# A change to a kernel

A Trainium2 kernel in Tile. Each change is traced through the code before it is run; then its result is given, and at the end why.

## The inputs

From the reference program:

~~~python
D_MODEL = 1024
BATCH = 1
SEQ = 256
DEPTH = 2
DEC_BATCH = 8
DEC_SEQ = 1
PAST_LEN = 256
PAGE_SIZE = 128
HEAD_DIM = 64
MIX_WIDTH = D_MODEL
A_HEADS = (MIX_WIDTH // 2) // HEAD_DIM
A_WIDTH = A_HEADS * HEAD_DIM
B_WIDTH = MIX_WIDTH - A_WIDTH
B_GROUPS = 4
B_GROUP_DIM = B_WIDTH // B_GROUPS
CHUNK = 128
MOBA_BLOCK = 256
MOBA_TOPK = 3
ROPE_THETA = 500000.0
ROPE_DIMS = HEAD_DIM // 4
C_HEADS = (MIX_WIDTH // 2) // HEAD_DIM
C_WIDTH = C_HEADS * HEAD_DIM
D_WIDTH = MIX_WIDTH - C_WIDTH
POOL_WINDOWS = (2, 4, 8, 16)
POOL_GROUPS = len(POOL_WINDOWS)
POOL_GROUP_DIM = D_WIDTH // POOL_GROUPS
POOL_STATE = max(POOL_WINDOWS) - 1
Q_BLOCK = 128
D_FF = ((8 * D_MODEL // 3 + 255) // 256) * 256
CONV_W = 3
EPS = 1e-6
kernel_name = "moba_gmlp_stickbreaking_pool_convffn_step"
~~~

The reference program's inputs, by name, type and shape:

~~~text
x_prompt: float32 [1, 256, 1024]
x_sample: float32 [8, 1, 1024]
cache_l0_kv: float32 [20, 128, 2, 8, 64]
cache_l1_kv: float32 [20, 128, 2, 8, 64]
page_table: int32 [8, 2]
state_l1_pool: float32 [8, 15, 512]
state_ffn_conv: float32 [2, 8, 2, 2816]
l0_norm: float32 [1024]
l0_w_in: float32 [1024, 2560]
l0_sgu_gain: float32 [512]
l0_sgu_w: float32 [4, 128, 128]
l0_sgu_b: float32 [4, 128]
l0_w_out: float32 [1024, 1024]
l1_norm: float32 [1024]
l1_w_in: float32 [1024, 2048]
l1_pool_w: float32 [4, 128, 128]
l1_pool_scale: float32 [512]
l1_w_out: float32 [1024, 1024]
ffn_norm: float32 [2, 1024]
ffn_w_gate: float32 [2, 1024, 2816]
ffn_w_up: float32 [2, 1024, 2816]
ffn_conv_w: float32 [2, 3, 2816]
ffn_conv_b: float32 [2, 2816]
ffn_w_down: float32 [2, 2816, 1024]
final_norm: float32 [1024]
~~~

## The kernel

This version passes the check below. Parts that the changes do not touch are left out, as marked.

~~~python
from contextlib import ExitStack
import numpy as np
import concourse.bass as bass
import concourse.tile as tile
from concourse import mybir
from concourse._compat import with_exitstack
F32 = mybir.dt.float32
F32R = mybir.dt.float32r
BF16 = mybir.dt.bfloat16
I32 = mybir.dt.int32
AF = mybir.ActivationFunctionType
ALU = mybir.AluOpType
AX = mybir.AxisListType
PSUM = bass.MemoryType.PSUM
P = 128
D = 1024
KD = D // P
SEQ = 256
NS = 8
T = SEQ + NS
HD = 64
NH = 8
PAST = 256
PAGE = 128
NPG = PAST // PAGE
NPHYS = 20
SPE = 4
DFF = 2816
NF = DFF // P
EPS = 1e-6
MMB = 4
KQ = 5
WARM = 18
TW = 272
TF = 80
TG = ((0, TF), (TF, T))
YD = ((0, 0, 4, 4), (0, 4, 8, 8), (1, 2, 4, 4), (1, 0, 2, 0), (1, 4, 6, 6), (1, 6, 8, 7))
NEG = -1e30
SCALE = HD ** -0.5
POOLW = (2, 4, 8, 16)
NST = 15
def _split_order(ms, ks, group):
    half = len(ks) // 2
    out = []
    head, rest = ms[:group], ms[group:]
    for part in (ks[:half], ks[half:]):
        for m in head:
            out += [(m, k) for k in part]
    for m in rest:
        out += [(m, k) for k in ks]
    return out
OPEN = (KD - 2) * NF + 14
def _phases():
# ... lines 54 to 63 left out
    ph = []
    for l, ins in enumerate((in0, in1)):
        ph.append((f"in{l}", _split_order(ins, k8, 4) if l else q0 + [(m, k) for m in in0[4:] for k in k8]))
        ph.append((f"out{l}", _split_order(m8, kb, 4)))
        ph.append((f"ff{l}", _split_order(ff, k8, 4)))
        dn = [(m, k) for m in m8 for k in kd[m[1] % 2]]
        if l:
            dn.insert(OPEN, dn.pop((KD - 1) * NF))
        ph.append((f"dn{l}", dn))
    return ph
_PHASES = _phases()
_NB = sum(len(o) for _, o in _PHASES)
AHEAD = _NB - KD * NF + OPEN
C8 = 6
_CHUNKS = [8] * C8 + [16] * ((_NB - 8 * C8) // 16)
assert sum(_CHUNKS) == _NB
_COLS = {"in0": {"q": 0, "k": 4, "v": 8, "bu": 12, "bv": 16}, "in1": {"q": 0, "k": 4, "v": 8, "u": 12}}
def _pack_weights(w_in0, w_out0, w_in1, w_out1, gate, up, down):
    def blocks(w):
        kt, mt = w.shape[0] // P, w.shape[1] // P
        return w.reshape(kt, P, mt, P).transpose(2, 0, 1, 3).reshape(mt * kt, P, P), kt
# ... lines 85 to 109 left out
_FIRST = [((0, 2), (0, 1)), ((2, 4), (1, 1)), ((4, 8), (1, 2)), ((8, 12), (2, 3)), ((12, 16), (3, 4)), ((0, 0), (4, 5)), ((0, 0), (5, 8))]
def _first_cols(i):
    (b, e), (m, n) = _FIRST[i]
    return (KD if i == 0 else 0), (e - b) * P, (n - m) * T
def _pack_first(gain, x, chunks):
    w = np.concatenate([c.reshape(P, -1) for c in chunks[:2]], 1)
    rows = []
    for i, ((b, e), (m, n)) in enumerate(_FIRST):
        rows.append(np.concatenate(([gain] if i == 0 else []) + [w[:, b * P:e * P], x[:, m:n].reshape(P, -1)], 1).reshape(-1))
    return np.concatenate(rows)
_VEC = {}
def _vec_layout():
    o = 0
    for n, w in (("n1", 8), ("f0", 8), ("f1", 8), ("fin", 8), ("sg", 4), ("ps", 4),
                 ("cw", 2 * 3 * NF), ("cb", 2 * NF), ("w00", 4), ("b00", 4)):
        _VEC[n] = (o, w)
        o += w
    return o
_NVEC = _vec_layout()
_CST = {}
def _consts():
    f = np.float32
    parts = []
    def add(name, a):
        full = np.zeros((P, a.shape[1]), f)
        full[: a.shape[0]] = a
        _CST[name] = (sum(x.shape[1] for x in parts), a.shape[1])
        parts.append(full)
# ... lines 138 to 142 left out
    C, S = np.ones((P, T), f), np.zeros((P, T), f)
# ... lines 144 to 148 left out
    _EDGE = np.zeros((P, 384), f)
    _EDGE[r[1:], r[1:]], _EDGE[r, 2 * P + r] = 1, 1
    _ROPE = np.ascontiguousarray(np.concatenate([C, S], 1))
# ... lines 152 to 158 left out
    add("icnt", np.concatenate([np.tile((f(1) / np.minimum(np.arange(16) + 1, w).astype(f))[None, :], (P, 1)) for w in POOLW], 1))
    return np.ascontiguousarray(np.concatenate(parts, 1))
_CST_ARR = _consts()
_INS = [
# ... lines 163 to 167 left out
_OUTS = [
# ... lines 169 to 173 left out
def tile_decoder_step(ctx: ExitStack, tc: tile.TileContext, a):
# ... lines 175 to 179 left out
        def keep(i):
            return tc.keep_in_program_order(i) if fixed[0] else i
        def matmul(self, *x, **k):
            return self.keep(nc.tensor.matmul(*x, **k))
        def transpose(self, *x, **k):
            return self.keep(nc.tensor.transpose(*x, **k))
    pe = TensorE()
    con = ctx.enter_context(tc.tile_pool(name="con", bufs=1))
    rawp = ctx.enter_context(tc.tile_pool(name="rawp", bufs=3))
    wsp = ctx.enter_context(tc.tile_pool(name="wsp", bufs=4))
    up = ctx.enter_context(tc.tile_pool(name="up", bufs=27))
    pp = ctx.enter_context(tc.tile_pool(name="pp", bufs=6))
    sm = ctx.enter_context(tc.tile_pool(name="sm", bufs=3))
    drp = ctx.enter_context(tc.tile_pool(name="drp", bufs=1, space=bass.MemoryType.DRAM))
    psm = ctx.enter_context(tc.tile_pool(name="psm", bufs=MMB, space=PSUM))
    psa = ctx.enter_context(tc.tile_pool(name="psa", bufs=8 - MMB, space=PSUM))
    def f4(name, shape=(P, 4, T), dt=F32):
        return up.tile(list(shape), dt, tag="u", name=name)
    def mv(name):
        return [f4(f"{name}_{x}", (P, 4, TW), F32R) for x in "hl"]
    def hl(tiles, k):
        return tiles[k // 4][0][:, k % 4, :T], tiles[k // 4][1][:, k % 4, :T]
    def at(name):
        return psa.tile([P, 512], F32, tag="at", name=name)
    X = con.tile([P, KD, T], F32, name="X")
    VEC = con.tile([P, _NVEC], F32, name="VEC")
    CST = con.tile([P, _CST_ARR.shape[1]], F32, name="CST")
    PT = con.tile([1, NS * NPG], I32, name="PT")
    con.tile([P, 24], F32, name="room")
    CSTATE = con.tile([P, 2, 2, NF, NS], F32, name="CSTATE")
    C0 = con.tile([P, 2, NF, NS], F32, name="C0")
    PALL = con.tile([P, 4, NS, 16], F32, name="PALL")
    def mmb(name):
        return psm.tile([P, 512], F32, tag="mm", name=name)
    def vec(n):
        o, w = _VEC[n]
        return VEC[:, o:o + w]
    def cst(n):
        o, w = _CST[n]
        return CST[:, o:o + w]
# ... lines 220 to 226 left out
    NT = _NB // 8
    raws, splits = {}, {}
    issued = [None]
    def late(dst, src):
        issued[0] = tc.keep_in_program_order(nc.sync.dma_start(dst, src))
    def behind(i, j):
        tc.add_manual_dep(i.ins, j.ins.name, mybir.DependencyInfo(mybir.DependencyClass.NoSync, mybir.DependencyReason.DATA), reason="order")
    def wtiles(tt):
        return [wsp.tile([P, 8 * P], F32R, tag=f"w{x}", name=f"w{x}{tt}") for x in "hl"]
    def raw(ci):
        if ci not in raws:
            n = _CHUNKS[ci] * P
            r = f4(f"raw{ci}", (P, n)) if ci < C8 else rawp.tile([P, n], F32, tag="raw", name=f"raw{ci}")
            o = (coff[ci] - 16) * P * P
            raws[ci] = r
            src = a["w"][o:o + P * n].rearrange("(p f) -> p f", p=P)
            for e in range(0, n, n // 2 if ci == 2 else n):
                d = slice(e, e + (n // 2 if ci == 2 else n))
                late(r[:, d], src[:, d])
        return raws[ci]
    LOOK, ahead = 3, {}
    pos = [0]
    def split(t):
        for tt in range(len(splits), min(t + (2 if t in (3, 20, 21, 108) else LOOK), NT - 1) + 1):
            ci = chunk_of[tt]
            for c in range(ci, min(ci + 3, len(_CHUNKS))):
                raw(c)
            o = (tt * 8 - coff[ci]) * P
            src = raws[ci][:, o:o + 8 * P]
            h, l = splits[tt] = wtiles(tt)
            for i, j in zip((s.activation(h, src, AF.Copy), v.tensor_tensor(l, src, h.bitcast(F32), ALU.subtract)), ahead.pop(tt, ())):
                behind(i, j)
        return splits[t]
# ... lines 260 to 263 left out
    def within(i, j):
        for f in inner.pop((i, j), ()):
            f()
    def run(order, rhs, evac, hooks=None):
        hooks = sorted((hooks or {}).items())
        n = 0
        seen, left, ps = {}, {}, {}
        for m, k in order:
            left[m] = left.get(m, 0) + 1
        for m, k in order:
            i = pos[0]
            pos[0] += 1
            h, l = split(i // 8)
            c = (i % 8) * P
            if m not in ps:
                ps[m] = opened[m] = at(f"mm{i}") if i in spare else psm.tile([P, 512], F32, tag="mm", name=f"mm{i}")
                first = True
            else:
                first = False
            left[m] -= 1
            o = ps[m][:, :T]
            xh, xl = rhs(m, k)
            free = i >= AHEAD and m == ("o", KD - 1)
            pe.matmul(o, h[:, c:c + P], xh, start=first, stop=False, skip_group_check=free)
            if i < 4 * KD:
                four.append((o, h[:, c:c + P], l[:, c:c + P], xh, xl, m if left[m] == 0 else None))
                if len(four) == 4:
                    if i == 3:
                        turns = ((2, 0), (2, 1), (4, 0), (4, 1), (4, 2), (4, 3), (2, 2), (2, 3))
                    else:
                        turns = [(x, f) for x in ((4, 2) if i // 4 in (KQ - 1, KQ + 1, KQ + 2) else (2, 4)) for f in range(4)]
                    for j, (x, f) in enumerate(turns):
                        b, wh, wl, xh, xl, d = four[f]
                        pe.matmul(b, wl if x == 2 else wh, xh if x == 2 else xl, start=False, stop=d is not None and j > 3)
                    for b, _, _, _, _, d in four:
                        if d is not None:
                            evac(d, b)
                    four.clear()
            else:
                within(i, 0)
                pe.matmul(o, h[:, c:c + P], xl, start=False, stop=False, skip_group_check=free)
                within(i, 1)
                pe.matmul(o, l[:, c:c + P], xh, start=False, stop=left[m] == 0, skip_group_check=free)
                if left[m] == 0:
                    evac(m, o)
            n += 1
            while hooks and n >= round(8 * (hooks[0][0] + 1)):
                for f in hooks.pop(0)[1]:
                    f()
    orders = dict(_PHASES)
    regs = []
    def page_regs(n):
        i = len(regs)
        loads, vals = nc.values_load_multi_w_load_instructions(PT[0:1, i:i + n], [mybir.EngineType.SP], min_val=0, max_val=NPHYS - 1)
        for x in loads:
            behind(x, issued[0])
        regs.extend(vals)
    CS = f4("ropecs", (P, 2, T))
# ... lines 322 to 345 left out
    GAIN = first[0][0]
# ... lines 347 to 353 left out
    ones = con.tile([P, P], F32, name="ones")
    v.memset(ones, 1.0)
    onesr = con.tile([P, P], F32R, name="onesr")
    g.tensor_copy(onesr, ones)
    epst = con.tile([P, 1], F32, name="epst")
    v.memset(epst, EPS)
    def operand_tile(dst, m, src, gain, pin=False):
        h, l = dst[0][:, m % 4, :T], dst[1][:, m % 4, :T]
        i = s.activation(h, src, AF.Copy, scale=gain)
        j = v.scalar_tensor_tensor(l, src, gain, h.bitcast(F32), ALU.mult, ALU.subtract)
        if pin:
            tc.keep_in_program_order(i)
            tc.keep_in_program_order(j)
    class Norm:
        def __init__(self, name, two=False):
            self.name, self.two, self.last = name, two, []
            self.acc = None
            self.seeded = False
        def seed(self, x):
            self.acc, self.seeded = x, True
        def add(self, m, src=None):
            q = sm.tile([P, T], F32, tag="sq", name=f"sq_{self.name}{m}")
# ... lines 376 to 382 left out
            elif m == (0 if self.seeded else 1):
                n = sm.tile([P, T], F32, tag="acc", name=f"acc_{self.name}", bufs=2)
# ... lines 385 to 388 left out
        def finish(self, pin=False, cut=False, inv=False):
            if not cut:
                return rstd_of([self.acc] + self.last, 1.0 / D, self.name, pin, eps=not self.seeded)
            return rstd_of(cut_sum(self.acc, self.name), 1.0 / D, self.name, pin, w=onesr, inv=inv)
    cast = [None]
    def cut_sum(x, name, e=g, pin=False):
        if name in ("f0", "n1", "f1"):
            h, l = [pp.tile([P, 384], F32R, tag="p", name=f"acc{c}_{name}")[:, o:o + T] for c, o in (("h", 24), ("l", 16))]
        else:
            h, l = [sm.tile([P, T], F32R, tag="rz", name=f"acc{c}_{name}", bufs=4) for c in "hl"]
        cast[0] = s.activation(h, x, AF.Copy)
        if pin:
            tc.keep_in_program_order(cast[0])
            return [h, l], lambda: tc.keep_in_program_order(v.tensor_tensor(l, x, h.bitcast(F32), ALU.subtract))
        e.tensor_tensor(l, x, h.bitcast(F32), ALU.subtract)
        return [h, l]
    def rstd_of(parts, scale, name, pin=False, bank=None, w=None, inv=False, eps=True):
        p = (bank or at)(f"ns_{name}")
        for i, x in enumerate(parts):
            mm = pe.matmul(p[:, :T], ones if w is None else w, x, start=i == 0, stop=i == len(parts) - 1)
            if pin:
                tc.keep_in_program_order(mm)
        R = sm.tile([P, T], F32, tag="R", name=f"R_{name}", bufs=2)
        if inv:
            L = sm.tile([P, T], F32, tag="rinv", name=f"L_{name}", bufs=1)
# ... lines 414 to 418 left out
    def rstd_from(p, scale, name, eps=True, R=None):
        if R is None:
            R = sm.tile([P, T], F32, tag="R", name=f"R_{name}", bufs=2)
        s.activation(R, p[:, :T], AF.Ln, bias=epst if eps else 0.0, scale=scale)
        last[0] = s.activation(R, R, AF.Exp, scale=-0.5)
        return R
    last, held_by = [None], [None]
    def halves(h, l, src, pin=False):
        i = s.activation(h, src, AF.Copy)
        if pin:
            tc.keep_in_program_order(i)
        held_by[0] = v.tensor_tensor(l, src, h.bitcast(F32), ALU.subtract)
    def page_list(cache, name, turned=None):
        tiles, todo = [], []
        def load(i):
            if i % NPG == 0:
                tiles.append(f4(f"{name}_{i}", (P, NPG, 512)))
            src = cache if turned is None or i < NPG * SPE else turned
            late(tiles[i // NPG][:, i % NPG, :], src[bass.ds(regs[i], 1), :, :].rearrange("o p f -> (o p) f"))
        return tiles, [lambda i=i: load(i) for i in range(NS * NPG)]
    def drip_of(todo, n):
        def f():
            for _ in range(min(n, len(todo))):
                todo.pop(0)()
        return f
    def sample_z(name):
        qz = f4(f"qz_{name}", (P, 4, NS, 32))
        g.memset(qz, 0.0)
        return qz
    def sample_q(qz, q4, copy):
        flat = qz.rearrange("p t s c -> p t (s c)")
        for c in range(2):
            b = 64 * c
            copy(flat[b:b + 64, :, c::34], q4[b:b + 64, :, SEQ:T])
        return qz
    def sample_score(ps, qz, kt, seqs):
        for sq in seqs:
            for t in range(4):
                pe.matmul(ps[32 * t:32 * t + 32, :PAST].rearrange("p (g k) -> p g k", g=NPG), qz[:, t, sq, :],
                          kt[sq][:, :, t * P:(t + 1) * P], start=sq == 0, stop=sq == NS - 1, skip_group_check=True)
    def to_pz(src, fn):
        for pg in range(NPG):
            x = src[:, pg * P:(pg + 1) * P].rearrange("p (t x) -> p t x", x=32)[:, :, :2 * NS].rearrange("p t (s c) -> p t s c", c=2)
            s.activation(PZ[:, pg, :, 0:NH].rearrange("p s (t c) -> p t s c", c=2), x[:, :, :SPE], fn)
    def sample_av(st, pz, vtiles, name):
        pv = at(f"pv_{name}")
        for pg in range(NPG):
            for sq in range(SPE):
                pe.matmul(pv[32 * sq:32 * sq + 32, :], pz[:, pg, sq, :], vtiles[sq][:, pg, :],
                          start=pg == 0, stop=pg == NPG - 1, skip_group_check=True)
        s.activation(st["msk"], pv, AF.Copy)
    def sample_out(msk, name):
        out = []
        ps = [at(f"po_{name}{r}") for r in range(2)]
        for t in range(4):
            for r, po in enumerate(ps):
                o, a0 = (HF - 2) * t, r * HF
                pe.transpose(po[:, o:o + HF], msk[a0:a0 + HF, t * P:(t + 1) * P], ident[a0:a0 + HF, a0:a0 + HF])
        for r, po in enumerate(ps):
            for c in range(2):
                out.append((64 * c, r, po[64 * c:64 * c + 64, c:c + 4 * HF:NH].rearrange("p (t s g) -> p t s g", t=4, s=2)[:, :, :, 0:2]))
        return out
    def of_half(x, r):
        return x.rearrange("p t (g r s) -> p t r s g", g=2, r=2)[:, :, r]
    def spread_of(name, st, pr, vtiles):
        zd = drp.tile([2 * (NS - SPE), 4, PAST], F32, name=f"zd_{name}")
        spread = {}
        def store():
            for t in range(4):
                late(zd[:, t], st[pr][32 * t + 2 * SPE:32 * t + 2 * NS, :PAST])
            st["osam"] = sm.tile([P, 4, NS], F32, tag="osam", name=f"osam_{name}", bufs=1)
        def load(i):
            pb = spread[i] = f4(f"pb{i}_{name}", (P, 4, PAST))
            for c in range(2):
                late(pb[64 * c:64 * c + 64], zd[2 * i + c].unsqueeze(0).to_broadcast([64, 4, PAST]))
        def value(n, then=None):
            i, t = n // 4, n % 4
            x = spread[i][:, t, :].rearrange("p (g k) -> p g k", g=NPG)
            j = v.tensor_tensor_reduce(out=x, in0=x, in1=vtiles[SPE + i][:, :, t * P:(t + 1) * P], scale=1.0, scalar=0.0,
                                       op0=ALU.mult, op1=ALU.add, accum_out=st["osam"][:, t, SPE + i:SPE + i + 1])
            tc.keep_in_program_order(j)
            if n == 15 and then is not None:
                ahead[then] = cast[0], j
        return store, load, value
    PZ = con.tile([P, NPG, SPE, 32], F32, name="PZ")
    g.memset(PZ, 0.0)
    qz0 = sample_z("l0")
    HF = P // 2
    def turn(blocks, name, bank=None):
        ps = [(bank or at)(f"{name}_{r}") for r in range(2)]
        for i, x in enumerate(blocks):
            for r, p in enumerate(ps):
                a0 = r * HF
                pe.transpose(p[:, i * HF:(i + 1) * HF], x[a0:a0 + HF, :], ident[a0:a0 + HF, a0:a0 + HF])
        return ps
    def v_turn(vt, src, ts, name, bank=None, e=None):
        n = len(ts)
        ps = turn([src[:, t, kb * P:(kb + 1) * P] for kb in range(2) for t in ts], f"vtp_{name}{ts[0]}", bank)
        for r, p in enumerate(ps):
            d, x = vt.rearrange("p b (t r d) -> p b t r d", r=2, d=HF)[:, :, ts[0]:ts[0] + n, r, :], p[:, :2 * n * HF].rearrange("p (b t d) -> p b t d", b=2, t=n)
            if (e[r] if isinstance(e, tuple) else e) is v:
                held_by[0] = v.tensor_copy(d, x)
            else:
                s.activation(d, x, AF.Copy)
    def p_turn(dst, ws, name, pin=False, e=None, after=None, bank=None):
        ps = turn([w[:, i * P:(i + 1) * P] for w in ws for i in range(3)], name, bank)
        for r, p in enumerate(ps):
            d, x = dst.rearrange("p h (i r d) -> p (h i) r d", r=2, d=HF)[:, :, r, :], p[:, :6 * HF].rearrange("p (x d) -> p x d", d=HF)
            i = v.tensor_copy(d, x) if e is v else s.activation(d, x, AF.Copy)
            held_by[0] = i
            if pin:
                tc.keep_in_program_order(i)
            if after is not None:
                behind(i, after)
    def av(pav, vt, w, h):
        o = pav[64 * (h % 2):64 * (h % 2) + 64, :SEQ]
        pe.matmul(o, vt[:, 0, h * HD:(h + 1) * HD], w[:, :SEQ], start=True, stop=False)
        pe.matmul(o[:, P:], vt[:, 1, h * HD:(h + 1) * HD], w[:, SEQ:], start=False, stop=True)
    def gelu_set():
        tc.keep_in_program_order(s.preload_act_table_set("gelu_apprx_tanh_and_others"))
    def sigmoid_set():
        tc.keep_in_program_order(s.preload_act_table_set("sigmoid_and_others"))
    def lnexp():
        tc.keep_in_program_order(s.preload_act_table_set("natural_log_exp_and_others"))
    class Hooks(dict):
        def at(self, n, f, *args):
            self.setdefault(n, []).append(lambda: f(*args))
    def conv_prep(l):
        cw = vec("cw")
        w = lambda i: cw[:, (l * 3 + i) * NF:(l * 3 + i + 1) * NF].unsqueeze(2).to_broadcast([P, NF, NS])
        t = sm.tile([P, NF, NS], F32, tag="cprep", name=f"cprep{l}", bufs=1)
        g.tensor_tensor(C0[:, l], CSTATE[:, l, 0], w(0), ALU.mult)
        g.tensor_tensor(t, CSTATE[:, l, 1], w(1), ALU.mult)
        g.tensor_tensor(C0[:, l], C0[:, l], t, ALU.add)
        nc.sync.dma_start(a[f"cs{l}"], CSTATE[:, l, 1])
    def ffn(l, xg, R, down_evac, hooks=None):
        cw, cb = vec("cw"), vec("cb")
        wc = lambda i, j: cw[:, (l * 3 + i) * NF + j:(l * 3 + i) * NF + j + 1]
        cvo = sm.tile([P, NF, 10], F32, tag="cvo", name=f"cvo{l}", bufs=1)
        act = [mv(f"a{l}_{i}") for i in range((NF + 3) // 4)]
        half = {}
        def evac(m, o):
            n, j = m
            if n == "g":
                wk = f4(f"wk{l}_{j}", (P, 2, T))
                C = wk[:, 0, :]
                G = wk[:, 1, :]
# ... lines 566 to 575 left out
            else:
                wk = half.pop(j)
                C, A = wk[:, 0, :], wk[:, 1, :]
# ... lines 579 to 586 left out
    def residual(gain, name, operand=True, R=None, plain=False):
        xg = [mv(f"xg_{name}{i}") for i in range(2)] if operand else None
        nrm = Norm(name, not operand)
        def evac(m, o):
            m = m[1]
            if R is not None and not plain:
                z = sm.tile([P, T], F32, tag="rz", name=f"z_{name}{m}", bufs=4)
# ... lines 594 to 605 left out
    def pick(xg):
        return lambda m, k: hl(xg, k)
    def sub(ph, names):
        return [(m, k) for m, k in orders[ph] if m[0] in names]
# ... lines 610 to 612 left out
    def square(m):
        tc.keep_in_program_order(s.activation(sqw[m // 4][:, m % 4, :], xin[m], AF.Square))
    for tt in range(2):
        splits[tt] = wtiles(tt)
    def part(i, eng):
        (b, e), _ = _FIRST[i]
        h, l = [w[:, (b % 8) * P:(b % 8) * P + (e - b) * P] for w in splits[b // 8]]
        src = first[i][1]
        tc.keep_in_program_order(s.activation(h, src, AF.Copy) if eng is s else v.tensor_copy(h, src))
        return lambda: tc.keep_in_program_order(v.tensor_tensor(l, src, h.bitcast(F32), ALU.subtract))
    def whole(tt, cut=(0, 8)):
        if tt not in splits:
            splits[tt] = wtiles(tt)
        c = slice(cut[0] * P, cut[1] * P)
        h, l = [x[:, c] for x in splits[tt]]
        ci = chunk_of[tt]
        o = (tt * 8 - coff[ci]) * P
        src = raws[ci][:, o + c.start:o + c.stop]
        tc.keep_in_program_order(s.activation(h, src, AF.Copy))
        tc.keep_in_program_order(v.tensor_tensor(l, src, h.bitcast(F32), ALU.subtract))
    def operand(m):
        operand_tile(xg[m // 4], m, xin[m], GAIN[:, m:m + 1], pin=True)
# ... lines 635 to 653 left out
    add = lambda o, x, y: tc.keep_in_program_order(v.tensor_tensor(o, x, y, ALU.add))
# ... lines 655 to 662 left out
    R0, held = [], []
    def norm0():
        p = at("ns_n0")
        def one(i):
            tc.keep_in_program_order(pe.matmul(p[:, :T], onesr, x0[i], start=i == 0, stop=i == 1))
        blk(38, one, 0)
        blk(40, one, 1)
        blk(40, lambda: root0(p))
    def root0(p):
        R = rstd_from(p, 1.0 / D, "n0")
        R0.append(R)
        for m, o in held[:4]:
            tc.keep_in_program_order(in0_evac(m, o))
        for i in range(2):
            j = tc.keep_in_program_order(v.tensor_tensor(rope[:, i, :], CS[:, i, :], R, ALU.mult))
        ahead[8] = last[0], j
        for m, o in held[4:]:
            in0_evac(m, o)
    maskb0 = con.tile([P, 384], BF16, name="maskb0")
    g.memset(maskb0[:, P:SEQ], 0.0)
    def masks():
        for b in (0, SEQ):
            tc.keep_in_program_order(s.activation(maskb0[:, b:b + P], cst("m0"), AF.Copy))
# ... lines 686 to 688 left out
    def in0_evac(m, o):
# ... lines 690 to 693 left out
        if n in "qk":
            d = (q4 if n == "q" else k4)[:, t, :]
            z = sm.tile([P, T], F32, tag="rz", name=f"rz_{n}{t}", bufs=4)
# ... lines 697 to 709 left out
    vtiles, vload = page_list(a["vp0"], "V0", a["vt0"])
    st0 = {}
    vt = f4("vt0", (P, 2, 512))
    catA, catB = mv("catA0"), mv("catB0")
    def heads(t):
        return [(q4[b:b + 64, t, :], k4[b:b + 64, t, :]) for b in (0, 64)]
    def s_qk(t):
        pss, hd = [(mmb if t == 2 else at)(f"S0_{2 * t + i}") for i in range(2)], heads(t)
        for ps, (qh, kh) in zip(pss, hd):
            tc.keep_in_program_order(pe.matmul(ps[:, 0:P], qh[:, 0:P], kh[:, 0:P], start=True, stop=False, skip_group_check=True))
        for ps, (qh, kh) in zip(pss, hd):
            tc.keep_in_program_order(pe.matmul(ps[:, P:384], qh[:, P:SEQ], kh[:, 0:SEQ], start=False, stop=True, skip_group_check=True))
        if t == 3:
            for u in range(2):
                s_tr(u)
        for i, ps in enumerate(pss):
            s_soft(2 * t + i, ps)
    def s_soft(h, ps):
        st = sm.tile([P, 4], F32, tag="st", name=f"st0_{h}")
        pr = pp.tile([P, 384], F32, tag="p", name=f"p0_{h}")
        for i, c in enumerate((slice(0, P), slice(P, 384))):
            v.tensor_tensor_reduce(out=pr[:, c], in0=ps[:, c], in1=maskb0[:, c], scale=-1.0, scalar=-NEG, op0=ALU.add, op1=ALU.min, accum_out=st[:, i:i + 1])
        for i, c in enumerate((slice(0, P), slice(P, 384))):
            e = s.activation(pr[:, c], pr[:, c], AF.Exp, bias=st[:, i:i + 1], scale=-1.0, accum_out=st[:, 2 + i:3 + i])
            st0["exp", h, i] = e
        i = v.reciprocal(st[:, 2:4], st[:, 2:4])
        if h > 5:
            behind(i, st0["sum"])
        v.tensor_scalar(pr[:, 0:P], pr[:, 0:P], st[:, 2:3], None, ALU.mult)
        s.activation(pr[:, P:384], pr[:, P:384], AF.Copy, scale=st[:, 3:4])
        st0["p", h] = pr
    def s_tr(t):
        pT = st0["pT", t] = f4(f"pT0_{t}", (P, 2, 384))
        p_turn(pT, [st0.pop(("p", 2 * t + i)) for i in range(2)], f"pt0_{t}", e=v if t > 1 else s, after=cast[0] if t < 2 else None, bank=mmb if t == 1 else None)
    def s_av(t):
        w = st0.pop(("pT", t))
        pav = at(f"pav0_{t}")
        for hh in range(2):
            av(pav, vt, w[:, hh, :], 2 * t + hh)
        halves(catA[0][:, t, :SEQ], catA[1][:, t, :SEQ], pav[:, :SEQ])
    L1 = PAST + 1
    def sm_soft():
        own = sm.tile([P, 4, 32], F32, tag="own", name="own", bufs=1)
# ... lines 753 to 757 left out
        for t in range(4):
            pe.matmul(pS[32 * t:32 * t + 32, PAST:L1], own[:, t, :], ones[:, 0:1], start=True, stop=True, skip_group_check=True)
        st = sm.tile([P, 2], F32, tag="sts", name="sts", bufs=1)
        ahead[19] = st0["mu"], v.tensor_reduce(st[:, 0:1], pS[:, :L1], AX.X, ALU.max, negate=True)
        pr = pp.tile([P, L1], F32, tag="p", name="psamp")
        s.activation(pr, pS[:, :L1], AF.Exp, bias=st[:, 0:1], accum_out=st[:, 1:2])
        v.reciprocal(st[:, 1:2], st[:, 1:2])
        v.tensor_scalar(pr, pr, st[:, 1:2], None, ALU.mult)
        ow = sm.tile([P, 4 * NS], F32, tag="ow", name="ow", bufs=1)
        v.tensor_scalar(ow, cst("sm"), pr[:, PAST:L1], None, ALU.mult)
        st0["ps"], st0["ow"] = pr, ow
    def sm_tr():
        pr = st0["ps"]
        pP = mmb("pP")
        for pg in range(NPG):
            pe.transpose(pP[:, pg * P:(pg + 1) * P], pr[:, pg * P:(pg + 1) * P], ident)
        to_pz(pP, AF.Copy)
        pO = mmb("pO")
        pe.matmul(pO[:, :4 * NS], cst("hs"), st0["ow"], start=True, stop=True)
        ob = sm.tile([P, 4, NS], F32, tag="ob", name="ob", bufs=1)
        s.activation(ob, pO[:, :4 * NS].rearrange("p (t s) -> p t s", s=NS), AF.Copy)
        st0["ob"] = ob
        st0["msk"] = f4("msk0", (P, 512))
    def sm_out():
        ob = st0["ob"]
        v.tensor_tensor(ob, ob, v4[:, :, SEQ:T], ALU.mult)
        for b, r, po in sample_out(st0["msk"], "l0"):
            s.activation(of_half(st0["osam"][b:b + 64], r)[..., 0:1], po[..., 0:1], AF.Copy)
    def sm_cut():
        osam = st0["osam"]
        v.tensor_tensor(osam, osam, st0["ob"], ALU.add)
        halves(catA[0][:, :, SEQ:T], catA[1][:, :, SEQ:T], osam)
    sguc = f4("sguc", (P, 2, 4, P))
    def sgu_load():
        late(sguc[:, 0], a["sguw"].rearrange("p (g t) -> p g t", t=P))
        late(sguc[:, 1], a["sgub"].rearrange("p (g t) -> p g t", t=P))
    def sgu_mask():
        tril = sm.tile([P, P], F32, tag="tril", name="tril", bufs=1)
        tc.keep_in_program_order(v.tensor_scalar(tril, cst("m0"), 0.0, None, ALU.is_lt))
        v.tensor_tensor(tril, tril, ident, ALU.add)
        g.tensor_tensor(sguc[:, 0], sguc[:, 0], tril.unsqueeze(1).to_broadcast([P, 4, P]), ALU.mult)
    def sum4(e, t4, name):
        acc = sm.tile([P, T], F32, tag="acc", name=name, bufs=2)
        tc.keep_in_program_order(e.tensor_tensor(acc, t4[:, 0, :], t4[:, 1, :], ALU.add))
        e.tensor_tensor(acc, acc, t4[:, 2, :], ALU.add)
        st0["sum"] = e.tensor_tensor(acc, acc, t4[:, 3, :], ALU.add)
        return acc
    SUM1, SUM2 = v, v
    def gm_first():
        gelu_set()
        tc.keep_in_program_order(s.activation(bv4, bv4, AF.Gelu_apprx_tanh))
        lnexp()
    def gm_mean():
        st0["acc"] = cut_sum(sum4(SUM1, bv4, "bsum"), "bsum")
    def gm_var():
        pmu = mmb("pmu")
        for i, x in enumerate(st0["acc"]):
            pe.matmul(pmu[:, :T], onesr, x, start=i == 0, stop=i == 1)
        mu = sm.tile([P, T], F32, tag="sq", name="mu")
        i = s.activation(mu, pmu[:, :T], AF.Copy, scale=1.0 / 512)
        st0["mu"] = i
        behind(st0["exp", 5, 0], i)
# ... lines 820 to 824 left out
    def gm_norm():
        Rb = rstd_of(st0["acc"], 1.0 / 512, "sgu", bank=mmb, w=onesr)
        for t in range(4):
            v.scalar_tensor_tensor(bv4[:, t, :], bv4[:, t, :], vec("sg")[:, t:t + 1], Rb, ALU.mult, ALU.mult)
        bvn = sm.tile([P, 4, NS], F32, tag="bvn", name="bvn", bufs=1)
        g.tensor_copy(bvn, bv4[:, :, SEQ:T])
        st0["bvn"] = bvn
        st0["vgt"] = f4("vgt", (P, 2, 512))
    def gm_tr():
        v_turn(st0["vgt"], bv4, range(4), "sgu", mmb, v)
    def gm_own():
        wide = lambda n: vec(n).unsqueeze(2).to_broadcast([P, 4, NS])
        bs = bv4[:, :, SEQ:T]
        g.tensor_tensor(bs, bs, wide("w00"), ALU.mult)
        g.tensor_tensor(bs, bs, wide("b00"), ALU.add)
    def gm_gate(t):
        pf = (at if t == 3 else mmb)(f"pf{t}")
        for c in range(2):
            pe.matmul(pf[:, c * P:(c + 1) * P], st0["vgt"][:, c, t * P:(t + 1) * P], sguc[:, 0, t, :], start=True, stop=True)
        v.tensor_tensor(bv4[:, t, :SEQ].rearrange("p (c t) -> p c t", c=2), pf[:, :SEQ].rearrange("p (c t) -> p c t", c=2),
                        sguc[:, 1, t, :].unsqueeze(1).to_broadcast([P, 2, P]), ALU.add)
        v.tensor_tensor(bu4[:, t, :], bu4[:, t, :], bv4[:, t, :], ALU.mult)
        halves(catB[0][:, t, :T], catB[1][:, t, :T], bu4[:, t, :])
    def gm_gelu():
        i = s.preload_act_table_set("gelu_apprx_tanh_and_others")
        tc.keep_in_program_order(i)
        behind(i, last[0])
        tc.keep_in_program_order(s.activation(bu4, bu4, AF.Gelu_apprx_tanh))
    hk = Hooks()
    fixed[0] = True
    blk = lambda b, f, *x: hk.at(b / 8 - 1, f, *x)
    def sm_q():
        st0["qz"] = sample_q(qz0, q4, lambda o, i: s.activation(o, i, AF.Copy))
    def sm_score():
        st0["sc"] = mmb("sc0")
        sample_score(st0["sc"], st0["qz"], ktiles, range(NS))
    def hold(tt):
        ahead[tt] = cast[0], held_by[0]
    def late_x(m):
        late(X[:, m, :], a["x"].rearrange("p (m t) -> p m t", t=T)[:, m, :])
    for n in range(8):
        blk(32 + 8 * n, drip_of(kload, 2))
# ... lines 867 to 889 left out
    blk(144, hold, 21)
    blk(152, gm_own)
    for t in range(4):
        blk(152, gm_gate, t)
    blk(152, hold, 22)
    blk(159, lambda: sample_av(st0, PZ, vtiles, "l0"))
    blk(156, lambda: late(a["bvn"], st0["bvn"]))
    sm_store, sm_load, sm_value = spread_of("l0", st0, "ps", vtiles)
    blk(134, sm_store)
    for i, b in enumerate((136.0, 136.0, 138.0, 138.0)):
        blk(b, sm_load, i)
    for i in range(16):
        blk(160, sm_value, i)
    run(orders["in0"], pick(xg), in0_evac, hk)
    nc.sync.dma_start(a["v0"], v4)
    hk = Hooks()
    blk(4, sm_out)
    blk(4, lambda: v_turn(vt, v4, range(4), "v0", e=s))
    blk(4, sm_cut)
    blk(4, hold, 23)
    blk(15, hold, 24)
    for t in range(4):
        blk(9, s_av, t)
    blk(24, lnexp)
    blk(20, lambda: late(CSTATE, a["cstate"].rearrange("p (l i j s) -> p l i j s", l=2, i=2, j=NF)))
    for l in range(2):
        blk(40, conv_prep, l)
    xg, nrm, evac = residual(vec("f0"), "f0")
    run(orders["out0"], pick([catA, catB]), evac, hk)
    fixed[0] = False
    R = nrm.finish(cut=True)
    gelu_set()
    xg1, nrm1, evac = residual(vec("n1"), "n1", R=R)
    ktiles, kload = page_list(a["kt1"], "K1")
    vtiles, vload = page_list(a["vp1"], "V1", a["vt1"])
    hk = Hooks()
    for n in range(8):
        hk.at(n, drip_of(kload, 2))
    ffn(0, xg, R, evac, hk)
    late(PALL, a["pstate"].rearrange("p (g s i) -> p g s i", g=4, s=NS))
    xg = xg1
    q4, k4, v4 = f4("q4b"), f4("k4b"), f4("v4b")
    vt = f4("vt1", (P, 2, 512))
    catA, catB = mv("catA1"), mv("catB1")
    pw = f4("pw", (P, 4, P))
    late(pw, a["poolw"].rearrange("p (g d) -> p g d", d=P))
    plp = sm.tile([P, 4, NST], F32, tag="plp", name="plp", bufs=1)
    icnt = cst("icnt").rearrange("p (g i) -> p g i", g=4)
    st1 = {}
    qz1 = sample_z("l1")
    early = []
    def norm1():
        x = cut_sum(nrm1.acc, "n1")
        p = at("ns_n1")
        R1.append(None)
        def one(i):
            pe.matmul(p[:, :T], onesr, x[i], start=i == 0, stop=i == 1)
        def last_one():
            nonlocal R
            one(1)
            R = rstd_from(p, 1.0 / D, "n1")
            sigmoid_set()
            R1[0] = R
            for m, o in early:
                in1_evac(m, o)
# ... lines 955 to 957 left out
    edge = f4("edge", (P, 384))
    late(edge, a["edge"])
    keeps = [con.tile([P, 385], F32, name=f"keep{i}") for i in range(2)]
    for z in keeps:
        g.memset(z[:, P:P + 1], 0.0)
        g.memset(z[:, 384:385], 0.0)
    def stick(w, z, t):
        n, keep = 384, keeps[t % 2]
        for a0, a1 in ((1, P), (P + 1, n)):
            s.activation(keep[:, a0:a1], z[:, a0:a1], AF.Sigmoid, scale=-1.0)
        s.activation(w, z, AF.Sigmoid)
        v.tensor_tensor_scan(keep[:, 1:n][:, ::-1], keep[:, 1:n][:, ::-1], edge[:, 1:][:, ::-1], 0.0, ALU.mult, ALU.max)
        v.tensor_tensor(w, w, keep[:, 1:], ALU.mult)
    def stick_all(w, z):
        n = PAST
        keep = pp.tile([P, n], F32, tag="p", name="keep_s")
        s.activation(keep, z, AF.Sigmoid, scale=-1.0)
        s.activation(w, z, AF.Sigmoid)
        v.tensor_tensor_scan(keep[:, ::-1], keep[:, ::-1], edge[:, P:P + 1].to_broadcast([P, n]), 1.0, ALU.mult, ALU.max)
        v.tensor_tensor(w[:, :n - 1], w[:, :n - 1], keep[:, 1:], ALU.mult)
    def z_qk(t):
        pss = [at(f"Z1_{2 * t + i}") for i in range(2)]
        hd = [(q4[b:b + 64, t, :], k4[b:b + 64, t, :]) for b in (0, 64)]
        for ps, (qh, kh) in zip(pss, hd):
            pe.matmul(ps[:, 0:P], qh[:, 0:P], kh[:, 0:P], start=True, stop=False, skip_group_check=True)
        for ps, (qh, kh) in zip(pss, hd):
            pe.matmul(ps[:, P:384], qh[:, P:SEQ], kh[:, 0:SEQ], start=False, stop=True, skip_group_check=True)
        for i, ps in enumerate(pss):
            w = st1["w", 2 * t + i] = pp.tile([P, 384], F32, tag="p", name=f"w1_{2 * t + i}")
            stick(w, ps[:, :384], 2 * t + i)
        if t == 3:
            lnexp()
    def z_tr(t, pin=False):
        pT = st1["pT", t] = f4(f"pT1_{t}", (P, 2, 384))
        p_turn(pT, [st1.pop(("w", 2 * t + hh)) for hh in range(2)], f"pt1_{t}", pin)
    def z_av(t):
        pav, pT = at(f"pav1_{t}"), st1.pop(("pT", t))
        for hh in range(2):
            av(pav, vt, pT[:, hh, :], 2 * t + hh)
        halves(catA[0][:, t, :SEQ], catA[1][:, t, :SEQ], pav[:, :SEQ])
    def zs_q():
        st1["qz"] = sample_q(qz1, q4, v.tensor_copy)
    def zs_score():
        ps = at("sc1")
        sample_score(ps, st1["qz"], ktiles, range(NS))
        w = st1["zs"] = pp.tile([P, PAST], F32, tag="p", name="zs")
        stick_all(w, ps[:, :PAST])
    def zs_tr():
        pP = mmb("pP1")
        for pg in range(NPG):
            pe.transpose(pP[:, pg * P:(pg + 1) * P], st1["zs"][:, pg * P:(pg + 1) * P], ident)
        to_pz(pP, AF.Copy)
        st1["msk"] = f4("msk1", (P, 512))
    def zs_out():
        osam = st1["osam"]
        for b, r, po in sample_out(st1["msk"], "l1"):
            v.tensor_copy(of_half(osam[b:b + 64], r)[..., 0:1], po[..., 0:1])
        halves(catA[0][:, :, SEQ:T], catA[1][:, :, SEQ:T], osam, True)
    PW = 16
    U, A, B = [f4(f"pool{x}", (P, 4, PW + SEQ)) for x in "uab"]
    for z in (U, A, B):
        g.memset(z[:, :, 0:PW], 0.0)
    pl = f4("pl")
    def pool_in(t, o):
        v.tensor_tensor(U[:, t, PW:], o[:, :SEQ], R[:, :SEQ], ALU.mult)
        v.tensor_tensor(PALL[:, t, :, NST], o[:, SEQ:T], R[:, SEQ:T], ALU.mult)
    def pool_sum():
        g.tensor_copy(plp, U[:, :, PW + SEQ - NST:])
        src = U
        for t, W in enumerate(POOLW):
# ... lines 1028 to 1031 left out
            hd = sm.tile([P, 16], F32, tag="hd", name=f"hd{t}", bufs=2)
            v.tensor_tensor(hd[:, :W], src[:, t, PW:PW + W], icnt[:, t, :W], ALU.mult)
            v.tensor_tensor(pl[:, t, :W], hd[:, :W], U[:, t, PW:PW + W], ALU.subtract)
            ss = sm.tile([P, NS], F32, tag="ss", name=f"ss{t}", bufs=2)
            v.tensor_reduce(ss, PALL[:, t, :, 16 - W:16], AX.X, ALU.add)
            v.scalar_tensor_tensor(pl[:, t, SEQ:T], ss, 1.0 / W, PALL[:, t, :, NST], ALU.mult, ALU.subtract)
    def pool_cut():
        st1["pw"] = f4("pwr", (P, 2, 4, P), F32R)
        st1["pl"] = mv("plr")
        for src, h, l in ((pw, st1["pw"][:, 0], st1["pw"][:, 1]), (pl, *(i[:, :, :T] for i in st1["pl"]))):
            s.activation(h, src, AF.Copy)
            v.tensor_tensor(l, src, h.bitcast(F32), ALU.subtract)
    def pool_mix(t):
        pm = mmb(f"pm{t}")
        w = [st1["pw"][:, i, t, :] for i in range(2)]
        x = [i[:, t, :T] for i in st1["pl"]]
        for i, j in ((0, 0), (0, 1), (1, 0)):
            pe.matmul(pm[:, :T], w[i], x[j], start=i + j == 0, stop=i == 1)
        hh, ll = catB[0][:, t, :T], catB[1][:, t, :T]
        gs = vec("ps")[:, t:t + 1]
        s.activation(hh, pm[:, :T], AF.Copy, scale=gs)
        i = v.scalar_tensor_tensor(ll, pm[:, :T], gs, hh.bitcast(F32), ALU.mult, ALU.subtract)
        if t == 3:
            ahead[111] = cast[0], i
    def in1_evac(m, o):
        n, t = m
        if R1 == [None]:
            early.append((m, o))
            return
        if n == "q":
            v.scalar_tensor_tensor(q4[:, t, :], o, SCALE, R, ALU.mult, ALU.mult)
        elif n == "u":
            pool_in(t, o)
        else:
            v.tensor_tensor((k4 if n == "k" else v4)[:, t, :], o, R, ALU.mult)
    hk = Hooks()
    fixed[0] = True
    blk = lambda b, f, *x: hk.at(b / 8 - 1, f, *x)
    blk(19, norm1)
    blk(33, pool_sum)
    for n in range(8):
        blk(40 + 8 * n, drip_of(vload, 2))
    blk(72, zs_q)
    blk(80, z_qk, 0)
    blk(80, zs_score)
    blk(93, zs_tr)
    zs_store, zs_load, zs_value = spread_of("l1", st1, "zs", vtiles)
    blk(90, zs_store)
    for i, b in enumerate((98.0, 100.0, 102.0, 106.0)):
        blk(b, zs_load, i)
    for i, b in enumerate((107.0, 107.0, 110.0, 112.0, 112.0, 112.0, 112.0, 114.0, 116.0, 120.0, 120.0, 127.9, 127.9, 127.9, 127.9, 127.9)):
        blk(b, zs_value, i, 113)
    blk(93, z_qk, 1)
    blk(93, z_tr, 0)
    blk(105, z_tr, 1, True)
    blk(105, z_qk, 2)
    blk(105, lambda: sample_av(st1, PZ, vtiles, "l1"))
    blk(117, z_qk, 3)
    blk(117, z_tr, 2)
    blk(84, late, a["poolp"], plp)
    blk(84, late, a["pools"], PALL)
    blk(112, late, a["k1"], k4)
    blk(74, pool_cut)
    for i, b in enumerate((109, 111, 113, 115)):
        blk(b, pool_mix, i)
    blk(117, lambda: v_turn(vt, v4, range(0, 2), "v1", mmb))
    run(orders["in1"], pick(xg), in1_evac, hk)
    hk = Hooks()
    blk(6, z_tr, 3, True)
    blk(6, lambda: v_turn(vt, v4, range(2, 4), "v1", mmb))
    blk(6, zs_out)
    for t in range(4):
        blk(11, z_av, t)
    blk(12, late, a["v1"], v4)
    xg, nrm, evac = residual(vec("f1"), "f1")
    run(orders["out1"], pick([catA, catB]), evac, hk)
    fixed[0] = False
    R, RI = nrm.finish(cut=True, inv=True)
    gelu_set()
    _, nrm, evac = residual(vec("fin"), "fin", operand=False, R=R, plain=True)
    def over_r(m):
        if m == 0:
            E = sm.tile([P, T], F32, tag="rz", name="eps_r", bufs=4)
            s.activation(E, RI, AF.Square, scale=(EPS * D / P) ** 0.5)
            nrm.seed(E)
        tc.keep_in_program_order(v.tensor_tensor(X[:, m, :], X[:, m, :], RI, ALU.mult))
    def add_x():
        o = opened["o", KD - 1][:, :T]
        tc.keep_in_program_order(v.tensor_tensor(o, o, X[:, KD - 1, :], ALU.add))
    hk = Hooks()
    for m in range(KD):
        hk.at(((m - (m == KD - 1)) * NF + 8) / 8 - 1, over_r, m)
    hk.at((OPEN + 1) / 8 - 1, add_x)
    HV = [slice(*c) for c in TG]
    fin4 = f4("fin4", (P, 2, T))
    keep = tc.keep_in_program_order
    def end(o):
        for c in HV:
            keep(s.activation(fin4[:, 0, c], o[:, c], AF.Square))
        keep(v.tensor_scalar(X[:, KD - 1, :], o, vec("fin")[:, KD - 1:KD], None, ALU.mult))
    ffn(1, xg, R, evac, hk)
    ns = [at(f"ns_end{i}") for i in range(2)]
    for i, c in enumerate(HV):
        keep(pe.matmul(ns[i][:, c], ones, nrm.acc[:, c], start=True, stop=False))
    for i, c in enumerate(HV):
        keep(pe.matmul(ns[i][:, c], ones, fin4[:, 0, c], start=False, stop=True))
    r = fin4[:, 1, :]
    for i, c in enumerate(HV):
        keep(s.activation(fin4[:, 0, c], ns[i][:, c], AF.Ln, bias=0.0, scale=1.0 / D))
        if i:
# ... lines 1142 to 1145 left out
    Y = []
# ... lines 1147 to 1155 left out
def _lay(inp):
# ... lines 1157 to 1160 left out
    vecs = {"n1": col(f["l1_norm"]), "f0": col(f["ffn_norm"][0]), "f1": col(f["ffn_norm"][1]),
            "fin": col(f["final_norm"]), "sg": col(f["l0_sgu_gain"]), "ps": col(f["l1_pool_scale"]),
            "cw": col(f["ffn_conv_w"].reshape(-1)), "cb": col(f["ffn_conv_b"].reshape(-1)),
            "w00": np.tile(f["l0_sgu_w"][:, 0, 0][None, :], (P, 1)), "b00": np.tile(f["l0_sgu_b"][:, 0][None, :], (P, 1))}
    ws = _pack_weights(f["l0_w_in"], f["l0_w_out"], f["l1_w_in"], f["l1_w_out"], f["ffn_w_gate"], f["ffn_w_up"], f["ffn_w_down"])
    xt = x.T.reshape(KD, P, T).transpose(1, 0, 2)
    return {
# ... lines 1168 to 1180 left out
        "sgub": np.tile(f["l0_sgu_b"].reshape(1, 512), (P, 1)),
        "poolw": f["l1_pool_w"].transpose(1, 0, 2).reshape(P, 512),
    }
def kernel(**inputs):
# ... lines 1185 to 1189 left out
    for n, arr in lay.items():
        arr = np.ascontiguousarray(arr)
        arrays["in_" + n] = arr
        aps[n] = nc.dram_tensor("in_" + n, arr.shape, mybir.dt.from_np(arr.dtype), kind="ExternalInput").ap()
    for n, shape in _OUTS:
        aps[n] = nc.dram_tensor("out_" + n, shape, F32, kind="ExternalOutput").ap()
# ... lines 1196 to 1201 left out
    def kv(k, w):
        st = np.stack([o[k].transpose(2, 1, 0).reshape(T, NH, HD), o[w].transpose(2, 1, 0).reshape(T, NH, HD)], 1)
        return st[None, :SEQ], st[SEQ:, None]
# ... lines 1205 to 1218 left out
~~~

## The check

Each version is built for the chip and then run in the instruction-level simulator with its race detector on. The run must end, and the outputs must be finite and agree with the reference within bounds. A version can fail by a data race, a semaphore race, a deadlock, NaN or inf, wrong values, a read of memory that it has not written, or a refusal by the build. The simulator fills memory that was never written with NaN and refuses most reads of bytes that still belong to an earlier tile. Tile gives a tile its slot at its first write; tiles of one tag take their slots in the order in which the code first writes them, while other ready work may be reordered; a deadlock over slots is found when the kernel is built.

## Change 1, to the kernel above

~~~diff
--- before.py
+++ after.py
@@ -24,7 +24,7 @@
 PAGE = 128
 NPG = PAST // PAGE
 NPHYS = 20
-SPE = 4
+SPE = 2
 DFF = 2816
 NF = DFF // P
 EPS = 1e-6
@@ -464,28 +464,26 @@
         pv = at(f"pv_{name}")
         for pg in range(NPG):
             for sq in range(SPE):
-                pe.matmul(pv[32 * sq:32 * sq + 32, :], pz[:, pg, sq, :], vtiles[sq][:, pg, :],
-                          start=pg == 0, stop=pg == NPG - 1, skip_group_check=True)
+                j = 32 * (NPG * sq + pg)
+                pe.matmul(pv[j:j + 32, :], pz[:, pg, sq, :], vtiles[sq][:, pg, :], start=True, stop=True, skip_group_check=True)
         s.activation(st["msk"], pv, AF.Copy)
     def sample_out(msk, name):
-        out = []
-        ps = [at(f"po_{name}{r}") for r in range(2)]
+        part = sm.tile([P, 4, SPE, NPG], F32, tag="part", name=f"part_{name}", bufs=1)
+        ps = [at(f"po_{name}{r}") for r in range(SPE)]
         for t in range(4):
             for r, po in enumerate(ps):
                 o, a0 = (HF - 2) * t, r * HF
                 pe.transpose(po[:, o:o + HF], msk[a0:a0 + HF, t * P:(t + 1) * P], ident[a0:a0 + HF, a0:a0 + HF])
         for r, po in enumerate(ps):
             for c in range(2):
-                out.append((64 * c, r, po[64 * c:64 * c + 64, c:c + 4 * HF:NH].rearrange("p (t s g) -> p t s g", t=4, s=2)[:, :, :, 0:2]))
-        return out
-    def of_half(x, r):
-        return x.rearrange("p t (g r s) -> p t r s g", g=2, r=2)[:, :, r]
+                b = 64 * c
+                s.activation(part[b:b + 64, :, r, :], po[b:b + 64, c:c + 4 * HF:NH].rearrange("p (t s g) -> p t s g", t=4, s=2)[..., 0], AF.Copy)
+        return part
     def spread_of(name, st, pr, vtiles):
         zd = drp.tile([2 * (NS - SPE), 4, PAST], F32, name=f"zd_{name}")
         spread = {}
         def store():
-            for t in range(4):
-                late(zd[:, t], st[pr][32 * t + 2 * SPE:32 * t + 2 * NS, :PAST])
+            late(zd.rearrange("r t k -> t r k"), st[pr].rearrange("(t r) k -> t r k", t=4)[:, 2 * SPE:2 * NS, :PAST])
             st["osam"] = sm.tile([P, 4, NS], F32, tag="osam", name=f"osam_{name}", bufs=1)
         def load(i):
             pb = spread[i] = f4(f"pb{i}_{name}", (P, 4, PAST))
@@ -497,7 +495,7 @@
             j = v.tensor_tensor_reduce(out=x, in0=x, in1=vtiles[SPE + i][:, :, t * P:(t + 1) * P], scale=1.0, scalar=0.0,
                                        op0=ALU.mult, op1=ALU.add, accum_out=st["osam"][:, t, SPE + i:SPE + i + 1])
             tc.keep_in_program_order(j)
-            if n == 15 and then is not None:
+            if n == 4 * (NS - SPE) - 1 and then is not None:
                 ahead[then] = cast[0], j
         return store, load, value
     PZ = con.tile([P, NPG, SPE, 32], F32, name="PZ")
@@ -781,8 +779,8 @@
     def sm_out():
         ob = st0["ob"]
         v.tensor_tensor(ob, ob, v4[:, :, SEQ:T], ALU.mult)
-        for b, r, po in sample_out(st0["msk"], "l0"):
-            s.activation(of_half(st0["osam"][b:b + 64], r)[..., 0:1], po[..., 0:1], AF.Copy)
+        part = sample_out(st0["msk"], "l0")
+        v.tensor_tensor(st0["osam"][:, :, :SPE], part[..., 0], part[..., 1], ALU.add)
     def sm_cut():
         osam = st0["osam"]
         v.tensor_tensor(osam, osam, st0["ob"], ALU.add)
@@ -896,10 +894,12 @@
     blk(156, lambda: late(a["bvn"], st0["bvn"]))
     sm_store, sm_load, sm_value = spread_of("l0", st0, "ps", vtiles)
     blk(134, sm_store)
-    for i, b in enumerate((136.0, 136.0, 138.0, 138.0)):
+    for i, b in enumerate((136.0,136.0,136.0,136.0,137.0,137.0)):
         blk(b, sm_load, i)
-    for i in range(16):
-        blk(160, sm_value, i)
+    late_values = (150,150,150,150,160,160,160,160,160,160,160,160,160,160,160,160,160,160,160,160,160,160,160,160)
+    for i, b in enumerate(late_values):
+        if b <= 160:
+            blk(b, sm_value, i)
     run(orders["in0"], pick(xg), in0_evac, hk)
     nc.sync.dma_start(a["v0"], v4)
     hk = Hooks()
@@ -907,6 +907,9 @@
     blk(4, lambda: v_turn(vt, v4, range(4), "v0", e=s))
     blk(4, sm_cut)
     blk(4, hold, 23)
+    for i, b in enumerate(late_values):
+        if b > 160:
+            blk(b - 160, sm_value, i)
     blk(15, hold, 24)
     for t in range(4):
         blk(9, s_av, t)
@@ -1010,8 +1013,8 @@
         st1["msk"] = f4("msk1", (P, 512))
     def zs_out():
         osam = st1["osam"]
-        for b, r, po in sample_out(st1["msk"], "l1"):
-            v.tensor_copy(of_half(osam[b:b + 64], r)[..., 0:1], po[..., 0:1])
+        part = sample_out(st1["msk"], "l1")
+        v.tensor_tensor(osam[:, :, :SPE], part[..., 0], part[..., 1], ALU.add)
         halves(catA[0][:, :, SEQ:T], catA[1][:, :, SEQ:T], osam, True)
     PW = 16
     U, A, B = [f4(f"pool{x}", (P, 4, PW + SEQ)) for x in "uab"]
@@ -1077,9 +1080,9 @@
     blk(93, zs_tr)
     zs_store, zs_load, zs_value = spread_of("l1", st1, "zs", vtiles)
     blk(90, zs_store)
-    for i, b in enumerate((98.0, 100.0, 102.0, 106.0)):
+    for i, b in enumerate((91.0,91.0,92.0,92.0,100.0,100.0)):
         blk(b, zs_load, i)
-    for i, b in enumerate((107.0, 107.0, 110.0, 112.0, 112.0, 112.0, 112.0, 114.0, 116.0, 120.0, 120.0, 127.9, 127.9, 127.9, 127.9, 127.9)):
+    for i, b in enumerate((107,110,112,112,112,113,114,116,116,116,116,116,117,117,120,120,120,120,127.9,127.9,127.9,127.9,127.9,127.9)):
         blk(b, zs_value, i, 113)
     blk(93, z_qk, 1)
     blk(93, z_tr, 0)
~~~

### Trace

1. The hunks in order.
- `SPE = 2`: `PZ` becomes `[P, 2, 2, 32]`, `zd` becomes `[12, 4, 256]`; `to_pz` slices `:SPE`; `page_list` switches to `turned` at page 4.
- `sample_av`: each (sq, pg) gets its own 32 partitions of PSUM tile `pv` (tag "at").
- `sample_out`: new SBUF tile `part` `[P,4,2,2]` (tag "part", bufs=1), two "at" banks, four ScalarE copies; `of_half` removed.
- `store`: four DMAs become one, with SBUF source `st[pr].rearrange("(t r) k -> t r k", t=4)`.
- `value`: last index becomes 23.
- `sm_out`, `zs_out`: a VectorE add of `part[..., 0]` and `part[..., 1]` into `osam[:, :, :2]`.
- Hook lists: six loads (tag "u") and 24 values per layer; a second loop in `out0` for b > 160.

2. `sample_av`. `j = 32 * (NPG * sq + pg)` gives (pg0,sq0)=0, (pg0,sq1)=64, (pg1,sq0)=32, (pg1,sq1)=96. Does one `start=True` spoil another's result? The Trainium skill, "PSUM — Partial Sum Buffer", states that the first-matmul flag clears written-bits only in the quadrants that the matmul writes. The four quadrants are distinct and nothing accumulates. All 128 partitions × 512 columns are written before `s.activation(st["msk"], pv, AF.Copy)`. All four contract over 128 partitions, so no second row tile enters the bank. This access is sound.

3. `PZ`. `g.memset(PZ, 0.0)` covers the smaller tile. `to_pz` writes `PZ[:, pg, :, 0:NH]` viewed as p, t=4, s=2, c=2 from `x[:, :, :SPE]`, which is also p, 4, 2, 2. Column h = 2t+c of sequence s takes score row 32t+2s+c. Shapes and meaning agree.

4. `sample_out`. `msk` partition 64·sq + 32·pg + h holds head h. For r = sq, `a0 = 64r`; the transpose puts `msk[a0:a0+64, t*128:(t+1)*128]` at columns `o = 62t`: 0..63, 62..125, 124..187, 186..249. The read `c:c+256:8` split as `(t s g)` with g=4, taking g=0, has column c + 64t + 32s. For t=0, c=0: columns 0 and 32, local 0 and 32, head 0 of pages 0 and 1. For t=1, c=1: 65 and 97, local 3 and 35, head 3. For t=3, c=1: 193 and 225, local 7 and 39, head 7. Head 2t+c has its features on partitions 64c..64c+63 of block t, which matches `b = 64 * c`. The overlapped columns 62, 63, 124, 125, 186 and 187 are never read, and the highest read column, 225, is below 250. Each row tile has its own bank `ps[r]`, and only ScalarE reads it. `part[b:b+64, :, r, :]` is 64×4×2, as is the source; c = 0, 1 and r = 0, 1 fill all of `part`.

5. `osam`. The add writes columns 0..1; both inputs are SBUF from partition 0. `value(n)` writes column `SPE + n // 4`: n=0 gives 2, n=12 gives 5, n=23 gives 7, each for t = n % 4. All 8 columns have a writer. In layer 0 every entry of `late_values` is at most 160, so all 24 run inside `in0` and the second loop adds nothing; `sm_cut` in `out0` follows them. In layer 1, 127.9 rounds to 128, the number of blocks in `in1` (16 × 8). `n == 23` still sets `ahead[113]` at that last hook.

6. Values against pages. `value` multiplies `spread[i][:, t, :]` (keys along the free dim) by `vtiles[SPE + i]`, so sequences 2..7 need turned pages. `src = cache if turned is None or i < NPG * SPE else turned` gives pages 0..3 plain and 4..15 turned, indexed by physical page register. The layout of `vt0` and `vt1` is in `_lay`, left out. In layer 1, `vload` drips sequence k at block 40+8k, so sequence 7 is traced at 96, before 107. The layer 0 drip lines are left out. Loads precede values: `spread[0]` at 136 before 150, `spread[5]` at 100 before 127.9.

7. The merged `store`. `st[pr]` is an SBUF tile: `psamp` `[128, 257]` in layer 0, `zs` `[128, 256]` in layer 1. The removed DMAs read partitions `32t+4·…` through dim 0, one slice per t. The new view splits the partition axis into t (4) and r (32), then slices r to 4:16. With row pitch ρ the pattern is [32ρ, 4], [ρ, 12], [1, 256], starting at partition 4. The intended rows are 4..15 for t=0, 36..47 for t=1, 100..111 for t=3. The DRAM side, t r k over `[12,4,256]`, is 4×12×256 and names each element once.

Does the chip reach those partitions? Dim 1 steps one whole partition, and it is not the leading dim. The Trainium skill, "DMA: Bandwidth & Descriptors", states that an SBUF-side pattern whose non-leading dim steps whole partitions is mis-addressed: the partition comes from dim 0 only, and later steps run on inside that partition's row. Only a destination walked through a shape register is exempt, and this is a static source. So r=1 would read ρ elements further along partition 4, past the 257 columns of `psamp`, into whatever follows in the "p" slots. The same page says to block such a transfer by separate DMAs, which is the loop that was removed. The operand breaks a hardware rule in both layers. It is a static property of the instruction, present at tracing, at block 134 of `in0`. The page says the vendor compiler rejects only the plain transposed form; whether this builder refuses the form is not certain. If it were let through, r=1..11 would be read from foreign or unwritten bytes.

8. Slots of tag "u" (27). Each layer now writes six `pb` tiles in place of four, and in layer 1 four of them are written at 91–92, before `msk1` and `pT1_0` at 93, and freed only from 107 on. Live around block 105 of `in1`: `xg` 4, q/k/v 3, `vt` 1, `vtiles` 8, `pb` 6, `edge` 1, `pwr`+`plr` 3, `msk1` 1, `pT1_0`, `pT1_1` 2: 29, with `catB1` following at 109. That exceeds 27, so some writes must wait. `pT1_1` could take a slot only after `pb0` or a V tile is released, and those values are traced after it; whether this closes a cycle depends on which engines the pinned copy blocks. The values run on VectorE from `pb0` and `vtiles[2]`, both written earlier, so `pb0` and that V tile can drain unless VectorE sits behind the pinned ScalarE copy. A slot deadlock is possible, not shown.

9. Weighing. PSUM use, `part`, `osam` and the indices close (steps 2–6). The slot count of step 8 is a possible deadlock, found only at scheduling, after tracing. The source pattern of step 7 is illegal on every schedule and is met first, while the DMA is built. The forecast is a refusal by the build for that partition-stepping operand, with a foreign-memory read or the slot deadlock as the next likely outcomes.

Verdict before the run: the build refuses it (chance of passing: 8 in 100).

### Result

The version deadlocked.

~~~text
DeadlockException: Deadlock detected!
Tile raw61_4994 (needed by I-4995, InstDMACopy from kernel.py::231) is waiting for a slot of tag 'raw' of pool 'rawp' (bufs=3); all of that tag's slots are held by raw58_4540, raw59_4674, raw60_4800.
Tile catB1_l_4175 (needed by I-4869, InstTensorScalarPtr from kernel.py::1056) is waiting for a slot of tag 'u' of pool 'up' (bufs=27); all of that tag's slots are held by V1_10_4579, V1_12_4671, V1_14_4761, V1_4_4467, V1_6_4502, V1_8_4535, catB1_h_4174, edge_4181, k4b_4169, msk1_4715, pT1_0_4734, pT1_1_4810, pb0_l1_4692, pb1_l1_4695, pb2_l1_4701, pb3_l1_4704, pb4_l1_4781, pb5_l1_4784, plr_h_4554, plr_l_4555, pwr_4553, q4b_4168, v4b_4170, xg_n10_h_1848, xg_n10_l_1849, xg_n11_h_1850, xg_n11_l_1851.
Tile wh112_4996 (needed by I-4998, InstActivation from kernel.py::257) is waiting for a slot of tag 'wh' of pool 'wsp' (bufs=4); all of that tag's slots are held by wh108_4676, wh109_4764, wh110_4802, wh111_4990.
Tile pm3_4909 (needed by I-4910, InstMatmult from kernel.py::183) is waiting for a slot of tag 'mm' of pool 'psm' (bufs=4); all of that tag's slots are held by mm864_4891, pm0_4864, pm1_4877, pm2_4896.
If the tiles on a line above must be live at the same time, raise bufs= for their tag or give some of them another tag.
  line 1199, in kernel: with tile.TileContext(nc, schedule_with_timeline_sim=True) as tc:
~~~

## Trying a fix

Step 8 only suspected this deadlock, at another tile. The 'u' line shows 27 slots held: six V1 tiles, six pb tiles, catB1_h and fourteen others. catB1_l, the 28th, is first written by I-4869, the VectorE operation of pool_mix(0) at block 109. pb0 and V1_4 need values 0 to 3 before they are free, and the change's list traces values 1 to 3 at 110, 112 and 112. Those values are pinned, so they evidently stay behind I-4869, which waits for their slots. The pm3, wh112 and raw61 lines follow from that stall. A repair has to finish sequence 2 before pool_mix(0). Moving three entries of the value list does so, while bufs and all six early loads stay.

~~~diff
--- before.py
+++ after.py
@@ -1083,5 +1083,5 @@
     for i, b in enumerate((91.0,91.0,92.0,92.0,100.0,100.0)):
         blk(b, zs_load, i)
-    for i, b in enumerate((107,110,112,112,112,113,114,116,116,116,116,116,117,117,120,120,120,120,127.9,127.9,127.9,127.9,127.9,127.9)):
+    for i, b in enumerate((107,107,108,108,112,113,114,116,116,116,116,116,117,117,120,120,120,120,127.9,127.9,127.9,127.9,127.9,127.9)):
         blk(b, zs_value, i, 113)
     blk(93, z_qk, 1)
~~~

Values 0 to 3 now precede block 109. With pb0 and V1_4 gone, 25 slots including catB1_h remain, so catB1_l fits as the 26th. By block 116 sequences 3 and 4 free four more, ahead of pT1_2 and vt1 at 117. The order of VectorE work is inferred from the message. The merged store with its partition-stepping source stays and has not yet been simulated, so wrong values or a refused read are the main remaining risk. Chance of passing: 70 in 100.

The patched version was refused by the build.

~~~text
ValueError: I-1207: the build refuses the DMA traced at kernel.py:231. Dim 1 of its source access pattern on psamp_1161, [[8224, 4], [257, 12], [1, 256]] ([step, count] in elements), steps 1 partition, but only dim 0's step may select partitions of SB. Step partitions in dim 0 only: reorder the other side of the copy instead, or issue one DMA for each step of dim 1.
  line 1201, in kernel: r = _run(nc, [arrays], core_ids=[0])
~~~

### A second try, on top of the first

The first try's deadlock is gone: scheduling now completes, and a fault that it hid shows, the one step 7 found. I-1207 is the merged store's DMA for layer 0, issued by late() from psamp. The pattern [[8224, 4], [257, 12], [1, 256]] has a row of 257 elements. Dim 0 steps 32 rows, so it moves over t, and dim 1 steps one row, so it moves over r, which selects a partition outside dim 0. The layer 1 store uses the same line with zs, whose row is 256. Reordering the DRAM side cannot help, because rows 4 to 15 of four 32-row groups have no single partition step. A repair can give each t its own DMA, with r in dim 0. One edit serves both layers, and SPE = 2 makes each slice twelve rows.

~~~diff
--- before.py
+++ after.py
@@ -484,5 +484,6 @@
         spread = {}
         def store():
-            late(zd.rearrange("r t k -> t r k"), st[pr].rearrange("(t r) k -> t r k", t=4)[:, 2 * SPE:2 * NS, :PAST])
+            for t in range(4):
+                late(zd[:, t], st[pr][32 * t + 2 * SPE:32 * t + 2 * NS, :PAST])
             st["osam"] = sm.tile([P, 4, NS], F32, tag="osam", name=f"osam_{name}", bufs=1)
         def load(i):
~~~

Each DMA now reads [row, 12] from one partition start and writes zd[:, t], and the four together cover all of zd once. No tile is added, so the slot counts of the first patch stand. The three extra pinned DMAs per layer shift the sync queue slightly ahead of the pb loads. What remains is that values have not yet been simulated: the paired sums through part and the turned pages for sequences 2 and 3 could still be wrong. Chance of passing: 82 in 100.

The patched version passed the check.

The pass confirms both patches together; the patched version was not run on a chip. The value order and the four-DMA store cure the deadlock and the refusal. They give up the single merged `store` and the later places of values 1 to 3. The first try's "A repair has to finish sequence 2 before pool_mix(0)" is too strict: by the count, one `pb` tile fewer at block 109 would also have left `catB1_l` the 27th slot. No run tested the store hunk alone.

## Why change 1 failed

By the check's rule and the message, a first write needs a free slot, so the reads that release one must not be ordered behind it. Before the change, four V and four `pb` tiles made 24 holders with both `catB1` tiles, so `bufs=27` sufficed.

For the `store`, the Trainium skill's "DMA: Bandwidth & Descriptors" takes an SBUF operand's partition from dim 0 alone. The four removed DMAs kept to that.

On a chip. The build stops while the instructions are being ordered, so no program exists and nothing reaches a chip.

The trace in hindsight. Step 7 found a real fault, but step 9 took its refusal as "met first, while the DMA is built". The runs show the reverse: the deadlock came first, and the refusal came only once scheduling had completed. The skill's page states that such a pattern builds and runs but mis-addresses, while this check's build refuses it.

Step 8 found the right tag and stopped at "possible, not shown". Its 29 counted `vt`, first written at 117, and eight V tiles, though `sample_av` frees two; the count is 26, then 28 with `catB1`. It suspected `pT1_1` and the pinned ScalarE copy, but `pT1_1` got a slot. "freed only from 107 on" should read 112. It also placed `msk1` at 93; `zs_tr` only declares it there, and its first write is the `s.activation(st["msk"], pv, AF.Copy)` of `sample_av` at 105.

It assumed "`pb0` and that V tile can drain" without setting the `pool_mix` at 109 against the pinned values after it. Both lists are printed.

Step 7's "`32t+4·…`" is garbled: the removed DMAs began at partition 32t+8.

To carry over. When a change adds tiles to a shared tag or loads them earlier, count the holders at each first write, and where the count passes `bufs`, check whether the reads that would release a slot are all ordered behind that write, by pins on one engine as here or by any other dependency. An illegal access pattern is no reason to stop there: a deadlock found at scheduling can come before its refusal, and both need mending.
